# A change to a kernel

A Trainium2 kernel in raw Bass. Each change is traced through the code before it is run; then its result is given, and at the end why.

## The inputs

From the reference program:

~~~python
D_MODEL = 1024
BATCH = 1
SEQ = 512
DEPTH = 2
N_EVEN = (DEPTH + 1) // 2
N_ODD = DEPTH // 2
EPS = 1e-6
S5_WIDTH = D_MODEL // 2
S5_GROUP = 16
S5_GROUPS = S5_WIDTH // S5_GROUP
S5_STATE = 64
HG_WIDTH = D_MODEL - S5_WIDTH
HG_HEAD_DIM = 128
HG_HEADS = HG_WIDTH // HG_HEAD_DIM
HG_CHUNK = 32
EVEN_IN = S5_WIDTH + 4 * HG_WIDTH
HEAD_DIM = 64
N_Q_HEADS = D_MODEL // HEAD_DIM
N_KV_HEADS = max(1, N_Q_HEADS // 8)
GQA_GROUP = N_Q_HEADS // N_KV_HEADS
Q_WIDTH = N_Q_HEADS * HEAD_DIM
KV_WIDTH = N_KV_HEADS * HEAD_DIM
WINDOW = 128
ATT_BLOCK = 128
N_GROUPS = 4
EXPERTS_PER_GROUP = 4
N_EXPERTS = N_GROUPS * EXPERTS_PER_GROUP
TOP_K = 2
D_EXPERT = D_MODEL // 4
kernel_name = "hybrid_s5_hgrn2_swa_hmoe"
~~~

The reference program's inputs, by name, type and shape:

~~~text
x: float32 [1, 512, 1024]
even_mix_norm: float32 [1, 1024]
even_in_proj: float32 [1, 1024, 2560]
s5_lambda_re: float32 [1, 32, 64]
s5_lambda_im: float32 [1, 32, 64]
s5_log_step: float32 [1, 32]
s5_b_re: float32 [1, 32, 64, 16]
s5_b_im: float32 [1, 32, 64, 16]
s5_c_re: float32 [1, 32, 16, 64]
s5_c_im: float32 [1, 32, 16, 64]
s5_d: float32 [1, 512]
s5_glu_w: float32 [1, 512, 512]
hgrn_lower_bounds: float32 [3, 512]
hgrn_o_norm: float32 [1, 128]
even_out_proj: float32 [1, 1024, 1024]
odd_mix_norm: float32 [1, 1024]
odd_wqkv: float32 [1, 1024, 1280]
odd_q_norm: float32 [1, 64]
odd_k_norm: float32 [1, 64]
odd_sinks: float32 [1, 16]
odd_out_proj: float32 [1, 1024, 1024]
moe_norm: float32 [2, 1024]
moe_router_group: float32 [2, 1024, 4]
moe_router_group_bias: float32 [2, 4]
moe_router_expert: float32 [2, 1024, 16]
moe_router_expert_bias: float32 [2, 16]
moe_w_gate: float32 [2, 16, 1024, 256]
moe_w_up: float32 [2, 16, 1024, 256]
moe_w_down: float32 [2, 16, 256, 1024]
~~~

## The kernel

This version passes the check below. Parts that the changes do not touch are left out, as marked.

~~~python
import math
import concourse.bass as bass
from concourse import mybir
from contextlib import ExitStack
P = 128
SEQ, D = 512, 1024
TT, KD = SEQ // P, D // P
S5W, PAIRS = 512, 16
HEADS, CH = 4, 32
NCHUNK = SEQ // CH
NQ, HD, WIN = 16, 64, 128
QW = NQ * HD
NG, EPG = 4, 4
NE = NG * EPG
FE = D // 4
SLOT = 2048
RING = 6
IN_SLOTS, GLU_SLOTS, OUT_SLOTS, EXP_SLOTS, QKV_SLOTS = 10, 1, 4, 3, 5
GLU0 = IN_SLOTS
OUT0 = GLU0 + GLU_SLOTS
EXP0 = [OUT0 + OUT_SLOTS]
QKV0 = EXP0[0] + NE * EXP_SLOTS
OUT1 = QKV0 + QKV_SLOTS
EXP0.append(OUT1 + OUT_SLOTS)
N_SLOTS = EXP0[1] + NE * EXP_SLOTS
CAP = P
OVER = SEQ - CAP
OVER_TILES = NE * (OVER // P)
EPS = 1e-6
def columns(widths):
    at, out = 0, {}
    for name, w in widths:
        out[name] = (at, at + w)
        at += w
    return out, at
CONST, N_CONST = columns([("ident", 128), ("time", 512), ("dist_first", 256), ("dist", 256), ("chunk_causal", 128),
                          ("chunk_reset", 512), ("before", 128), ("ones", 128), ("iota4", 4), ("row_of", 16),
                          ("slope", NQ)])
PARAM, N_PARAM = columns([("gain0", KD), ("gain1", KD), ("gain2", KD), ("gain3", KD), ("router0", KD * 20),
# ... lines 40 to 42 left out
MAGIC = 1.5 * 2.0 ** 23
MAGIC12 = 1.5 * 2.0 ** 11
TWO_PI = 6.283185
def trunk(nc, x_d, stream_d, cread_d, const_d, param_d, out_d):
    f32, i32 = mybir.dt.float32, mybir.dt.int32
    ALU, ACT, AX = mybir.AluOpType, mybir.ActivationFunctionType, mybir.AxisListType
    ctx = ExitStack()
    with ctx:
        def sb(name, n, dt=f32):
            return ctx.enter_context(nc.sbuf_tensor(name, [P, n], dt))
        def sem(name):
            return ctx.enter_context(nc.semaphore(name))
# ... lines 55 to 57 left out
        small, arena = sb("small", 1064), sb("arena", 23552)
        rows32, over32 = sb("rows32", 32, i32), sb("over32", 2 * NE * (OVER // P), i32)
        row_now, flag32 = sb("row_now", 4, i32), sb("flag32", 2, i32)
        PS = ctx.enter_context(nc.psum_tensor("PS", [P, 8, 512], f32))
        def cut(t, at, *dims):
            n = math.prod(dims)
            v = t[:, at:at + n]
            if len(dims) == 2:
                v = v.rearrange("p (a b) -> p a b", b=dims[1])
            if len(dims) == 3:
                v = v.rearrange("p (a b c) -> p a b c", b=dims[1], c=dims[2])
            return v
        def con(name):
            return const[:, CONST[name][0]:CONST[name][1]]
        def par(name):
            return param[:, PARAM[name][0]:PARAM[name][1]]
        x, xs, hT = cut(x_t, 0, TT, D), cut(xs_t, 0, TT, D), cut(hT_t, 0, KD, SEQ)
        ident = con("ident")
        rows_d = nc.dram_tensor("rows", [SEQ, D], f32)
        made_d = nc.dram_tensor("made", [2 * SEQ + 1, D], f32)
        uT = cut(arena, 0, 4, 512)
        BT = cut(arena, 2048, 2, 4, 128)
# ... lines 80 to 113 left out
        def ro(*dims):
            v = cut(arena, at_route[0], *dims)
            at_route[0] += math.prod(dims)
            return v
# ... lines 118 to 124 left out
        def sm(*dims):
            v = cut(small, at[0], *dims)
            at[0] += math.prod(dims)
            return v
        eps_t, half_pi, magic_t = sm(1), sm(1), sm(1)
        ssq, std, rstd = sm(TT), sm(TT), sm(TT)
        mag, turn, turn_hi, turn_lo = sm(PAIRS), sm(PAIRS), sm(PAIRS), sm(PAIRS)
        s5tmp = [sm(PAIRS) for _ in range(8)]
        step_t, sin1, cos1 = sm(PAIRS), sm(PAIRS), sm(PAIRS)
        lbmax, lbexp, lb, one_lb = sm(HEADS), sm(3, HEADS), sm(HEADS), sm(HEADS)
# ... lines 135 to 146 left out
        const_in, param_in, cread_in = sem("const_in"), sem("param_in"), sem("cread_in")
# ... lines 148 to 152 left out
        turned_psum, hT_done = sem("turned_psum"), sem("hT_done")
        turn_done, trig_done, bexp_done, bT_psum, bT_done = (sem("turn_done"), sem("trig_done"), sem("bexp_done"),
                                                             sem("bT_psum"), sem("bT_done"))
        lbsub, lbexped = sem("lbsub"), sem("lbexped")
# ... lines 157 to 189 left out
        def slot(i):
            return ring[:, (i % RING) * SLOT:(i % RING + 1) * SLOT]
        def if_over(engine, layer, body):
            engine.wait_ge(flag_set, layer + 1)
            count = engine.value_load(flag32[0:1, 0:1], min_val=0, max_val=2 * SEQ)
            with engine.If(count > 0):
                body(over[layer])
        def k512(i):
            return slot(i).rearrange("p (k n) -> p k n", n=512)
        @block.sync
        def _(sp):
            for tt in range(TT):
                sp.dma_start(x[:, tt, :], x_d[tt * P:(tt + 1) * P, :]).then_inc(x_in[tt], 16)
            for j in range(RING):
                sp.dma_start(slot(j), stream_d[j, :, :]).then_inc(slot_full[j], 16)
            with sp.Fori(1, N_SLOTS // RING) as i:
                for j in range(RING):
                    sp.wait_ge(slot_free, i * RING + (j - RING + 1))
                    sp.dma_start(slot(j), stream_d[bass.ds(i * RING + j, 1), :, :].rearrange("a p n -> (a p) n"))\
                        .then_inc(slot_full[j], 16)
            for tt in range(TT):
                sp.wait_ge(x_out, tt + 1)
                sp.dma_start(out_d[tt * P:(tt + 1) * P, :], x[:, tt, :]).then_inc(out_done, 16)
            sp.wait_ge(out_done, 16 * TT)
        @block.gpsimd
        def _(pool):
# ... lines 216 to 236 left out
            nc.gpsimd.tensor_tensor(cut(arena, 13312, 16, 128), cut(arena, 13312, 16, 128),
                                    par("o_gain").unsqueeze(1).to_broadcast([P, 16, 128]), ALU.mult).then_inc(hg_zero, 1)
            def send_rows(layer):
                pool.wait_ge(mix_psum, 8 * layer + 1)
                nc.gpsimd.memset(arena[:, 0:2048], 0.0)
                for tt in range(TT):
                    pool.wait_ge(rstd_done, TT * (2 * layer + 1) + tt + 1)
                    nc.gpsimd.tensor_scalar(xs[:, tt, :], x[:, tt, :], rstd[:, tt:tt + 1], None, ALU.mult)
                    pool.drain()
                    pool.dma_start(rows_d[tt * P:(tt + 1) * P, :], xs[:, tt, :]).then_inc(rows_in, 16)
            def fetch(j, index):
                return pool.indirect_dma_start(xrow[j], None, rows_d[:, :], bass.IndirectOffsetOnAxis(index, 0),
                                               bounds_check=SEQ - 1, oob_is_err=False)
            def store(j, index):
                return pool.indirect_dma_start(made_d[:, :], bass.IndirectOffsetOnAxis(index, 0), yrow[j], None,
                                               bounds_check=2 * SEQ, oob_is_err=False)
# ... lines 253 to 256 left out
                def fetch_rows(e):
                    if e >= 2:
                        pool.wait_ge(xT_psum, 2 * (layer * NE + e - 1))
                    fetch(e % 2, rows32[:, NE + e:NE + e + 1]).then_inc(got_row[e % 2], 16)
# ... lines 261 to 297 left out
            nc.gpsimd.memset(vpad, 0.0).then_inc(at_zero, 1)
            for u in range(8):
                pool.wait_ge(m_done, 2 * (u + 1))
                pr = probs[u % 2]
                nc.gpsimd.tensor_tensor(pr, pr, asum[u % 2].unsqueeze(2).to_broadcast([P, 8, 256]), ALU.mult)\
                    .then_inc(p_norm, 1)
            experts(1)
            experts_over(1)
        @block.scalar
        def _(act):
            act.dma_start(param[:, :], param_d).then_inc(param_in, 16)
            act.dma_start(const[:, :], const_d).then_inc(const_in, 16)
            act.dma_start(arena[:, 3072:7168], cread_d).then_inc(cread_in, 16)
            def deviation(occ, tt):
                act.activation(xs[:, tt, :], x[:, tt, :], ACT.Square, accum_out=ssq[:, tt:tt + 1])
                act.drain()
                act.activation(std[:, tt:tt + 1], ssq[:, tt:tt + 1], ACT.Sqrt, bias=eps_t, scale=1.0 / D).then_inc(std_done, 1)
            def norm(occ):
                for tt in range(TT + 1):
                    if tt < TT:
                        if occ == 0:
                            act.wait_ge(x_in[tt], 16)
                        else:
                            act.wait_ge(layer_done, tt + 1)
                        deviation(occ, tt)
                    if tt >= 1:
                        act.wait_ge(rstd_done, TT * occ + tt)
                        act.activation(xs[:, tt - 1, :], x[:, tt - 1, :], ACT.Copy, scale=rstd[:, tt - 1:tt]).then_inc(xs_done, 1)
            def token_turns(layer):
                for tt in range(TT + 1):
                    if tt < TT:
                        act.wait_ge(mix_done, 8 * layer + 2 * (tt + 1))
                        deviation(2 * layer + 1, tt)
                    if tt >= 1:
                        c = TT * layer + tt - 1
                        act.wait_ge(tok_psum, 2 * c + 1)
                        if tt >= 3:
                            act.wait_ge(logit_psum, c - 1)
                        act.activation(tokT[(tt - 1) % 2][:, 0:4, :], PS[:, 0, :].rearrange("p (a b) -> p a b", b=128),
                                       ACT.Copy).then_inc(tok_even, 1)
            act.wait_ge(consts_set, 3)
            act.wait_ge(turn_done, 1)
            act.activation(sin1, turn, ACT.Sin, scale=TWO_PI)
            act.activation(cos1, turn, ACT.Abs)
            act.drain()
            act.activation(cos1, cos1, ACT.Sin, scale=-TWO_PI, bias=half_pi).then_inc(trig_done, 1)
            act.wait_ge(lbsub, 1)
            act.activation(lbexp, lbexp, ACT.Exp).then_inc(lbexped, 1)
            norm(0)
            for cb in range(4):
                act.wait_ge(u_psum, cb + 1)
                act.activation(uT[:, cb, :], PS[:, 2 + cb % 2, :], ACT.Copy).then_inc(u_done, 1)
            def phase(i):
                if i >= 3:
                    act.wait_ge(out_prod, i - 2)
                act.activation(nsinT[i % 3], con("time"), ACT.Identity, scale=turn[:, i:i + 1], bias=magic_t)
                act.activation(cosT[i % 3], con("time"), ACT.Copy, scale=turn_hi[:, i:i + 1]).then_inc(phase_raw, 1)
            def table(i):
                act.wait_ge(phase_done, i + 1)
                act.activation(nsinT[i % 3], cosT[i % 3], ACT.Sin, scale=-TWO_PI)
                act.drain()
                act.activation(cosT[i % 3], cosT[i % 3], ACT.Abs)
                act.drain()
                act.activation(cosT[i % 3], cosT[i % 3], ACT.Sin, scale=-TWO_PI, bias=half_pi).then_inc(table_done, 1)
            act.wait_ge(turned_psum, 2 * TT)
            phase(0)
            phase(1)
            table(0)
            for i in range(PAIRS):
                if i + 2 < PAIRS:
                    phase(i + 2)
                act.wait_ge(proj_psum, i + 1)
                dst = (fT, qT0, v_tm, g_tm)[i // 4][:, i % 4, :]
                act.activation(dst, PS[:, 6 + i % 2, :], ACT.Silu if i // 4 in (1, 3) else ACT.Copy).then_inc(proj_done, 1)
                if i + 1 < PAIRS:
                    table(i + 1)
            act.activation(fT, fT, ACT.Sigmoid).then_inc(hg_act, 1)
            act.wait_ge(hg_dve, 1)
            act.activation(fT, fT, ACT.Ln).then_inc(hg_act, 1)
            act.wait_ge(hg_dve, 3)
            act.activation(qe1, ke2, ACT.Exp).then_inc(hg_act, 1)
            act.drain()
            act.activation(ke2, ke2, ACT.Exp, scale=-1.0).then_inc(hg_act, 1)
            act.activation(ke3, ke3, ACT.Exp).then_inc(hg_act, 1)
            act.activation(decay, fT.rearrange("p h (c j) -> p h c j", j=CH)[:, :, :, CH - 1], ACT.Exp)
            act.drain()
            act.activation(fT, fT, ACT.Exp).then_inc(hg_act, 1)
            for h in range(HEADS):
# ... lines 386 to 410 left out
                def silu(n):
                    act.wait_ge(gu_psum, n + 1)
                    act.activation(gate_s, PS[:, 2, 0:FE], ACT.Silu).then_inc(silu_done, 1)
                def rows(j, n, held):
                    act.wait_ge(y_psum2, n + 1)
                    if held is not None:
                        act.wait_ge(stored[j], held)
                    act.activation(yrow[j], PS[:, 4:6, :].rearrange("p a b -> p (a b)"), ACT.Copy).then_inc(yrow_done, 1)
# ... lines 419 to 430 left out
            def experts_over(layer):
                def body(s):
                    with act.Fori(0, OVER_TILES) as q:
                        act.wait_ge(s["gate_up"], q + 1)
                        act.activation(gate_s, PS[:, 2, 0:FE], ACT.Silu).then_inc(s["silu"], 1)
                        act.wait_ge(s["y_psum"], q + 1)
                        act.activation(yrow[0], PS[:, 4:6, :].rearrange("p a b -> p (a b)"), ACT.Copy).then_inc(s["yrow"], 1)
                    act.wait_ge(s["stored"], 16 * OVER_TILES)
                if_over(act, layer, body)
            def load_made(layer):
                for j in range(2):
                    act.wait_ge(stored[j], 16 * (NE // 2) * (layer + 1))
                for tt in range(TT):
                    act.dma_start(back[:, tt, :, :], made_d[1 + 2 * P * tt:1 + 2 * P * (tt + 1), :]
                                  .rearrange("(p a) d -> p a d", a=2)).then_inc(back_in[tt], 16)
# ... lines 446 to 448 left out
            load_made(0)
            norm(2)
            act.wait_ge(at_zero, 1)
            for tt in range(TT):
# ... lines 453 to 483 left out
        def _(dve):
            V = nc.vector
            def tt_(out, a, b, op):
                return V.tensor_tensor(out, a, b, op)
            def ts(out, a, s1, op0, s2=None, op1=None):
                return V.tensor_scalar(out, a, s1, s2, op0, op1) if op1 is not None else V.tensor_scalar(out, a, s1, None, op0)
            def stt(out, a, s, b, op0, op1):
                return V.scalar_tensor_tensor(out, a, s, b, op0, op1)
            def exact_exp(out, z, k, r, n):
                ts(r, z, -87.0, ALU.max, 88.0, ALU.min)
                dve.drain()
                ts(k, r, math.log2(math.e), ALU.mult, MAGIC, ALU.add)
                dve.drain()
                ts(k, k, MAGIC, ALU.subtract)
                dve.drain()
                stt(r, k, -0.693359375, r, ALU.mult, ALU.add)
                dve.drain()
                stt(r, k, 2.12194440e-4, r, ALU.mult, ALU.add)
                dve.drain()
                ts(out, r, 1.0 / 5040, ALU.mult)
                for c in (1.0 / 720, 1.0 / 120, 1.0 / 24, 1.0 / 6, 0.5, 1.0):
                    dve.drain()
                    stt(out, out, c, r, ALU.add, ALU.mult)
                dve.drain()
                ts(r, k, 127.0, ALU.add, 8388608.0, ALU.mult)
                dve.drain()
                V.tensor_copy(k.bitcast(i32), r)
                dve.drain()
                stt(out, out, 1.0, k, ALU.add, ALU.mult)
                dve.drain()
            def inverse(occ, tt):
                dve.wait_ge(std_done, TT * occ + tt + 1)
                V.reciprocal(rstd[:, tt:tt + 1], std[:, tt:tt + 1]).then_inc(rstd_done, 1)
            def scaled(mixer, tt):
                for b in range(2):
                    dve.wait_ge(turned_psum, 2 * (TT * mixer + tt) + b + 1)
                    tt_(hT[:, 4 * b:4 * b + 4, tt * 128:tt * 128 + 128], PS[:, b, :].rearrange("p (a b) -> p a b", b=128),
                        par(f"gain{2 * mixer}")[:, 4 * b:4 * b + 4].unsqueeze(2).to_broadcast([P, 4, 128]), ALU.mult)\
                        .then_inc(hT_done, 1)
            dve.wait_ge(param_in, 16)
            lr, li = par("lam_re"), par("lam_im")
            t0, t1, t2, t3, t4, t5, t6, t7 = s5tmp
            exact_exp(step_t, par("log_step"), t0, t1, PAIRS)
            tt_(t2, lr, step_t, ALU.mult)
            tt_(t3, li, step_t, ALU.mult)
            dve.drain()
            exact_exp(mag, t2, t0, t1, PAIRS)
            ts(t3, t3, 1.0 / (2 * math.pi), ALU.mult)
            dve.drain()
            ts(t0, t3, MAGIC, ALU.add)
            dve.drain()
            ts(t0, t0, MAGIC, ALU.subtract)
            dve.drain()
# ... lines 537 to 548 left out
            V.reciprocal(t0, t0)
            raw = par("bounds").rearrange("p (a b) -> p a b", b=HEADS)
            tt_(lbmax, raw[:, 0, :], raw[:, 1, :], ALU.max)
            dve.drain()
            tt_(lbmax, lbmax, raw[:, 2, :], ALU.max)
            dve.drain()
            tt_(lbexp, raw, lbmax.unsqueeze(1).to_broadcast([P, 3, HEADS]), ALU.subtract).then_inc(lbsub, 1)
            dve.wait_ge(trig_done, 1)
            tt_(t2, mag, cos1, ALU.mult)
# ... lines 558 to 564 left out
            tt_(t7, t2, li, ALU.mult)
            dve.drain()
            tt_(t4, t4, t5, ALU.add)
            tt_(t6, t6, t7, ALU.subtract)
            dve.drain()
            tt_(t4, t4, t0, ALU.mult)
            tt_(t6, t6, t0, ALU.mult)
            dve.drain()
            br = par("b_re").rearrange("p (a b) -> p a b", b=32)
            bi = par("b_im").rearrange("p (a b) -> p a b", b=32)
            z_re = t4.unsqueeze(2).to_broadcast([P, PAIRS, 32])
            z_im = t6.unsqueeze(2).to_broadcast([P, PAIRS, 32])
            w = [cut(arena, 19456 + 512 * i, PAIRS, 32) for i in range(4)]
            tt_(w[0], br, z_re, ALU.mult)
            tt_(w[1], bi, z_im, ALU.mult)
            tt_(w[2], bi, z_re, ALU.mult)
            tt_(w[3], br, z_im, ALU.mult)
            dve.drain()
            tt_(w[0], w[0], w[1], ALU.subtract)
            tt_(w[2], w[2], w[3], ALU.add).then_inc(bexp_done, 1)
            dve.wait_ge(lbexped, 1)
            tt_(lb, lbexp[:, 0, :], lbexp[:, 1, :], ALU.add)
            dve.drain()
            tt_(lb, lb, lbexp[:, 2, :], ALU.add)
            dve.drain()
            V.reciprocal(lb, lb)
            dve.drain()
            tt_(lb, lb, lbexp[:, 0, :], ALU.mult)
            dve.drain()
            ts(one_lb, lb, -1.0, ALU.mult, 1.0, ALU.add)
            dve.wait_ge(bT_psum, 1)
            V.tensor_copy(BT, PS[:, 6:8, :].rearrange("p a (b c) -> p a b c", c=128)).then_inc(bT_done, 1)
            for tt in range(TT + 1):
                if tt < TT:
                    inverse(0, tt)
                if tt >= 1:
                    scaled(0, tt - 1)
            for layer in range(2):
                w = par(f"router{layer}").rearrange("p (k n) -> p k n", n=20)
                tt_(w, w, par(f"gain{2 * layer + 1}").unsqueeze(2).to_broadcast([P, KD, 20]), ALU.mult)
            def phase(i):
                c, ns = cosT[i % 3], nsinT[i % 3]
                dve.wait_ge(phase_raw, i + 1)
                stt(c, ns, MAGIC, c, ALU.subtract, ALU.subtract)
                dve.drain()
                stt(c, con("time"), turn_lo[:, i:i + 1], c, ALU.mult, ALU.subtract)
                dve.drain()
                ts(c, c, 0.5, ALU.min, -0.5, ALU.max).then_inc(phase_done, 1)
            def products_in(i):
                c, ns = cosT[i % 3], nsinT[i % 3]
                re, im = PS[:, 2 * (i % 2), :], PS[:, 2 * (i % 2) + 1, :]
                dve.wait_ge(table_done, i + 1)
                dve.wait_ge(bu_done, i + 1)
                if i >= 1:
                    dve.wait_ge(zin_done, i)
                tt_(prod_in[0], re, c, ALU.mult)
                tt_(prod_in[1], im, ns, ALU.mult)
                tt_(prod_in[2], im, c, ALU.mult)
                tt_(prod_in[3], re, ns, ALU.mult).then_inc(prod_done, 1)
# ... lines 624 to 636 left out
            def skip(b):
                dve.wait_ge(y_used, 4 * (b + 1))
                stt(catT[:, b, :], uT[:, b, :], par("d_skip")[:, b:b + 1], PS[:, 4 + b % 2, :], ALU.mult, ALU.add)\
                    .then_inc(y_sum, 1)
            phase(0)
            phase(1)
            products_in(0)
            for i in range(PAIRS):
# ... lines 645 to 648 left out
                scan_and_products(i)
                if i % 4 == 2 and i > 4:
                    skip(i // 4 - 1)
            skip(3)
            dve.wait_ge(hg_act, 1)
            tt_(fT, fT, one_lb.unsqueeze(2).to_broadcast([P, HEADS, 512]), ALU.mult)
            dve.drain()
            tt_(fT, fT, lb.unsqueeze(2).to_broadcast([P, HEADS, 512]), ALU.add)
            dve.drain()
            ts(keep_k, fT, -1.0, ALU.mult, 1.0, ALU.add).then_inc(hg_dve, 1)
# ... lines 659 to 677 left out
            def masked(h):
                if h >= 2:
                    dve.wait_ge(o_psum, h - 1)
                for blk in range(4):
                    ins = tt_(diag4(h, blk), qT0[:, h, blk * 128:blk * 128 + 128].rearrange("p (c j) -> p c j", j=CH),
                              fT[:, h, blk * 128:blk * 128 + 128].rearrange("p (c j) -> p c j", j=CH), ALU.mult)
                ins.then_inc(qm_done, 1)
# ... lines 685 to 705 left out
            o16 = cut(hT_t, 0, 16, 128)
            tt_(o16, o16, ostd.unsqueeze(2).to_broadcast([P, 16, 128]), ALU.mult)
            dve.drain()
            dve.wait_ge(hg_zero, 3)
# ... lines 710 to 717 left out
            def residual(layer):
                def second_half(tt):
                    c = TT * layer + tt
                    dve.wait_ge(tok_psum, 2 * c + 2)
                    if tt >= 2:
                        dve.wait_ge(logit_psum, c - 1)
                    V.tensor_copy(tokT[tt % 2][:, 4:8, :], PS[:, 1, :].rearrange("p (a b) -> p a b", b=128)).then_inc(tok_odd, 1)
                def logits(tt):
                    dve.wait_ge(logit_psum, TT * layer + tt + 1)
                    stt(logit[:, 5 * tt:5 * tt + 5, :], PS[:, 2 + tt % 2, 0:20].rearrange("p (a b) -> p a b", b=4),
                        rstd[:, tt:tt + 1], par(f"bias{layer}").rearrange("p (a b) -> p a b", b=4), ALU.mult, ALU.add)\
                        .then_inc(logit_read, 1)
                for tt in range(TT + 2):
                    if tt < TT:
                        for n in (2 * tt, 2 * tt + 1):
                            dve.wait_ge(mix_psum, 8 * layer + n + 1)
                            xv = x[:, tt, (n % 2) * 512:(n % 2) * 512 + 512]
                            tt_(xv, xv, PS[:, 4 + n % 4, :], ALU.add).then_inc(mix_done, 1)
                        inverse(2 * layer + 1, tt)
                    if 1 <= tt <= TT:
                        second_half(tt - 1)
                    if tt >= 2:
                        logits(tt - 2)
            def list_rows(into):
                ts(absent, PS[:, 3, 128:144], 0.5, ALU.is_lt, 2.0e6, ALU.mult)
                dve.drain()
                return tt_(into, absent.unsqueeze(1).to_broadcast([P, 2, 16]),
                           PS[:, 3, 128:160].rearrange("p (o e) -> p o e", o=2), ALU.add)
            def hot_ranks():
                return tt_(rank_hot, con("time")[:, 0:128].unsqueeze(1).to_broadcast([P, 2 * TT, 128]),
                           ranks.unsqueeze(2).to_broadcast([P, 2 * TT, 128]), ALU.is_equal)
            def route(layer):
                def first_max(values, n, most, place, scratch, hot):
                    iota = con("iota4").unsqueeze(1).to_broadcast([P, n, 4])
                    V.reduce_max(most, values, AX.X)
                    dve.drain()
                    tt_(scratch, values, most.unsqueeze(2).to_broadcast([P, n, 4]), ALU.is_lt)
                    dve.drain()
                    stt(scratch, scratch, 64.0, iota, ALU.mult, ALU.add)
                    dve.drain()
                    V.tensor_reduce(place, scratch, AX.X, ALU.min)
                    dve.drain()
                    tt_(hot, iota, place.unsqueeze(2).to_broadcast([P, n, 4]), ALU.is_equal)
                    dve.drain()
                def tiles5(v):
                    return v.rearrange("p (t g) e -> p t g e", g=5)
                def tiles4(v):
                    return v.rearrange("p (t g) e -> p t g e", g=4)
# ... lines 766 to 809 left out
                def turn_rows(j, n):
                    for b in range(2):
                        dve.wait_ge(xT_psum, n * 2 + (b + 1))
                        tt_(xT[j][:, 4 * b:4 * b + 4, :], PS[:, b, :].rearrange("p (a b) -> p a b", b=128),
                            par(f"gain{2 * layer + 1}")[:, 4 * b:4 * b + 4].unsqueeze(2).to_broadcast([P, 4, 128]),
                            ALU.mult).then_inc(xT_done, 1)
                def gated(n):
                    dve.wait_ge(silu_done, n + 1)
                    tt_(hid, gate_s, PS[:, 2, FE:2 * FE], ALU.mult).then_inc(hid_done, 1)
                def turned_hidden(n):
                    dve.wait_ge(hidT_psum, n + 1)
                    V.tensor_copy(hidT, PS[:, 3, 0:256].rearrange("p (a b) -> p a b", b=128)).then_inc(hidT_done, 1)
# ... lines 822 to 833 left out
            def experts_over(layer):
                def body(s):
# ... lines 836 to 842 left out
                    with dve.Fori(0, OVER_TILES) as q:
                        dve.wait_ge(s["xT_psum"], q + 1)
                        for b in range(2):
                            ins = tt_(xT[0][:, 4 * b:4 * b + 4, :], PS[:, b, :].rearrange("p (a b) -> p a b", b=128),
                                      par(f"gain{2 * layer + 1}")[:, 4 * b:4 * b + 4].unsqueeze(2).to_broadcast([P, 4, 128]),
                                      ALU.mult)
                        ins.then_inc(s["xT"], 1)
# ... lines 850 to 854 left out
            def combine(layer, tt):
                dve.wait_ge(back_in[tt], 16 * (layer + 1))
                for a in range(2):
                    ins = stt(x[:, tt, :], back[:, tt, a, :], w_pair[:, tt, a:a + 1], x[:, tt, :], ALU.mult, ALU.add)
                    if a == 0:
                        dve.drain()
                ins.then_inc(x_out if layer else layer_done, 1)
# ... lines 862 to 865 left out
            for tt in range(TT):
                combine(0, tt)
                if tt >= 1:
                    inverse(2, tt - 1)
                if tt == 2:
                    scaled(1, 0)
            inverse(2, TT - 1)
            for tt in range(1, TT):
                scaled(1, tt)
            ts(kq_gain, par("q_gain"), HD ** -0.5, ALU.mult)
            for tt in range(TT):
                b = 2 + 3 * (tt % 2)
# ... lines 878 to 883 left out
                tt_(qv, PS[:, b:b + 2, :].rearrange("p a (c d) -> p (a c) d", d=HD),
                    qstd[:, 0:16].unsqueeze(2).to_broadcast([P, 16, HD]), ALU.mult)
                kv = kn[:, tt, :].rearrange("p (a b) -> p a b", b=HD)
                tt_(kv, PS[:, b + 2, 0:128].rearrange("p (c d) -> p c d", d=HD),
                    qstd[:, 16:18].unsqueeze(2).to_broadcast([P, 2, HD]), ALU.mult)
                dve.drain()
                tt_(qv, qv, kq_gain.unsqueeze(1).to_broadcast([P, 16, HD]), ALU.mult)
                tt_(kv, kv, par("k_gain").unsqueeze(1).to_broadcast([P, 2, HD]), ALU.mult).then_inc(qkn_done, 1)
            dve.wait_ge(at_zero, 1)
            for j in range(9):
# ... lines 894 to 896 left out
            def biased(u):
                n, jq = u // 2, u % 2
                pr = probs[u % 2]
                if u >= 2:
                    dve.wait_ge(pt_psum, 4 * (u - 1))
                table = con("dist_first") if n == 0 else con("dist")
                for t in range(2):
                    dve.wait_ge(s_psum, 2 * u + t + 1)
                    for j in (2 * t, 2 * t + 1):
                        for kv in range(2):
                            head = 8 * kv + 4 * jq + j
                            ins = stt(pr[:, 2 * j + kv, :], table, con("slope")[:, head:head + 1],
                                      PS[:, 5 * t + kv, (j % 2) * 256:(j % 2) * 256 + 256], ALU.mult, ALU.add)
                    ins.then_inc(s_biased, 1)
                dve.drain()
                sink = par("sinks").rearrange("p (v q j) -> p q j v", v=2, q=2)[:, jq, :, :]
                m = am[u % 2]
                V.reduce_max(m, pr, AX.X)
# ... lines 915 to 921 left out
            def summed(u):
                dve.wait_ge(p_exp, u + 1)
                tt_(asum[u % 2], aes[u % 2], ane[u % 2], ALU.add)
                dve.drain()
                V.reciprocal(asum[u % 2], asum[u % 2]).then_inc(m_done, 1)
            def turned(u):
                for b in range(4):
                    dve.wait_ge(pt_psum, 4 * u + b + 1)
                    if b == 0 and u >= 2:
                        dve.wait_ge(att_psum, u - 1)
                    V.tensor_copy(probsT[u % 2][:, b, :], PS[:, 2 + b % 2, :]).then_inc(pt_done, 1)
# ... lines 933 to 947 left out
        def _(pe):
            mm = nc.tensor.matmul
            T = nc.tensor.transpose
            def full(i):
                pe.wait_ge(slot_full[i % RING], 16 * (i // RING + 1))
            pending = [0]
            def give(ins):
                if pending[0]:
                    ins.then_inc(slot_free, pending[0])
                    pending[0] = 0
            def turn_tile(mixer, tt):
                c = TT * mixer + tt
                pe.wait_ge(xs_done, c + 1)
                for b in range(2):
                    if c >= 1:
                        pe.wait_ge(hT_done, 2 * c + b - 1)
                    for k in range(4):
                        at = (4 * b + k) * 128
                        ins = T(PS[:, b, k * 128:k * 128 + 128], xs[:, tt, at:at + 128], ident)
                        if b == 0 and k == 0:
                            give(ins)
                    ins.then_inc(turned_psum, 1)
            pe.wait_ge(const_in, 16)
            pe.wait_ge(bexp_done, 1)
            for ri in range(2):
                for b in range(4):
                    src = arena[:, 19456 + 1024 * ri + 128 * b:19456 + 1024 * ri + 128 * (b + 1)]
                    ins = T(PS[:, 6 + ri, b * 128:b * 128 + 128], src, ident)
            ins.then_inc(bT_psum, 1)
            for tt in range(TT):
                turn_tile(0, tt)
            pe.wait_ge(hT_done, 2 * TT)
            full(0)
            full(1)
            for cb in range(4):
                if cb >= 2:
                    pe.wait_ge(u_done, cb - 1)
                for k in range(KD):
                    ins = mm(PS[:, 2 + cb % 2, :], k512(k // 4)[:, k % 4, cb * 128:cb * 128 + 128], hT[:, k, :],
                             start=k == 0, stop=k == KD - 1)
                    if cb == 3 and k == 3:
                        ins.then_inc(slot_free, 1)
                ins.then_inc(u_psum, 1)
            pending[0] = 1
            def proj(i):
                s = 2 * (1 + i // 4)
                if i % 4 == 0:
                    full(s)
                    full(s + 1)
                if i == 0:
                    pe.wait_ge(bT_done, 1)
                if i >= 2:
                    pe.wait_ge(proj_done, i - 1)
                for k in range(KD):
                    w, h = k512(s + k // 4)[:, k % 4, :], hT[:, k, :]
                    lhsT, rhs = (w, h) if i < 8 else (h, w)
                    m = slice((i % 4) * 128, (i % 4) * 128 + 128)
                    ins = mm(PS[:, 6 + i % 2, :], lhsT[:, m], rhs, start=k == 0, stop=k == KD - 1)
                    if i % 4 == 3 and k == 3:
                        ins.then_inc(slot_free, 1)
                    elif k == 0:
                        give(ins)
                ins.then_inc(proj_psum, 1)
                if i % 4 == 3:
                    pending[0] = 1
            def inputs(i):
                b, q, s = i // 4, i % 4, i % 2
                if i >= 2:
                    pe.wait_ge(prod_done, i - 1)
                rows = slice(32 * q, 32 * q + 32)
                for ri in range(2):
                    ins = mm(PS[:, 2 * s + ri, :], BT[rows, ri, b, :], uT[rows, b, :], start=True, stop=True,
                             tile_position=(32 * q, 0))
                    if ri == 0:
                        give(ins)
                ins.then_inc(bu_done, 1)
            def readout(i):
                b = i // 4
                pe.wait_ge(ab_done, i + 1)
                if i % 4 == 0 and b >= 2:
                    pe.wait_ge(y_sum, b - 1)
                q = prod_out[i % 2]
                mm(PS[:, 4 + b % 2, :], Cx[:, 0, i, :], q[0], start=i % 4 == 0, stop=False)
                mm(PS[:, 4 + b % 2, :], Cx[:, 1, i, :], q[2], start=False, stop=i % 4 == 3).then_inc(y_used, 1)
            pe.wait_ge(u_done, 4)
            pe.wait_ge(cread_in, 16)
            inputs(0)
            inputs(1)
            for i in range(PAIRS):
                proj(i)
                if i >= 1:
                    readout(i - 1)
                if i + 2 < PAIRS:
                    inputs(i + 2)
            readout(PAIRS - 1)
            def head_scores(h):
                if h == 0:
                    pe.wait_ge(hg_dve, 5)
# ... lines 1046 to 1055 left out
                for blk in range(4):
                    m = slice(blk * 128, blk * 128 + 128)
                    ins = T(PS[:, 2, m], ke3[:, h, m], ident)
                ins.then_inc(ktr_psum, 1)
            def head_increments(h):
                pe.wait_ge(ktm_done, h + 1)
                if h >= 1:
                    pe.wait_ge(st_done, h)
                for c in range(NCHUNK - 1):
                    r = slice(32 * (c % 4), 32 * (c % 4) + 32)
                    ins = mm(PS[:, 3 + c % 4, (c // 4) * 128:(c // 4) * 128 + 128], ke3_tm[h % 2][r, c // 4, :],
                             v_tm[r, c // 4, h * 128:h * 128 + 128], start=True, stop=True, tile_position=(32 * (c % 4), 0))
                ins.then_inc(inc_psum, 1)
# ... lines 1069 to 1100 left out
            for h in range(HEADS):
# ... lines 1102 to 1104 left out
                for blk in range(4):
                    m = slice(blk * 128, blk * 128 + 128)
                    ins = T(PS[:, 2 + h % 2, m], o_all[:, h, m], ident)
                    if blk == 0:
                        give(ins)
                ins.then_inc(otr_psum, 1)
            def out_proj(layer, lhs, first):
                def turn_tokens(tt):
                    c = TT * layer + tt
                    pe.wait_ge(mix_done, 2 * c + 2)
                    for b in range(2):
                        if c >= 1:
                            pe.wait_ge((tok_even, tok_odd)[b], c)
                        for k in range(4):
                            at = (4 * b + k) * 128
                            ins = T(PS[:, b, k * 128:k * 128 + 128], x[:, tt, at:at + 128], ident)
                            if b == 0 and k == 0:
                                give(ins)
                        ins.then_inc(tok_psum, 1)
                def logits(tt):
                    w = par(f"router{layer}").rearrange("p (k n) -> p k n", n=20)
                    pe.wait_ge(tok_even, TT * layer + tt + 1)
                    pe.wait_ge(tok_odd, TT * layer + tt + 1)
                    if TT * layer + tt >= 2:
                        pe.wait_ge(logit_read, TT * layer + tt - 1)
                    for k in range(KD):
                        ins = mm(PS[:, 2 + tt % 2, 0:20], tokT[tt % 2][:, k, :], w[:, k, :], start=k == 0, stop=k == KD - 1)
                    ins.then_inc(logit_psum, 1)
                for tt in range(TT + 2):
                    if tt < TT:
                        for n in (2 * tt, 2 * tt + 1):
                            if n >= 4:
                                pe.wait_ge(mix_done, 8 * layer + n - 3)
                            for k in range(KD):
                                if n == 0 and k % 2 == 0:
                                    full(first + k // 2)
                                w = slot(first + k // 2).rearrange("p (k n) -> p k n", n=D)
                                ins = mm(PS[:, 4 + n % 4, :], lhs[:, k, tt * 128:tt * 128 + 128],
                                         w[:, k % 2, (n % 2) * 512:(n % 2) * 512 + 512], start=k == 0, stop=k == KD - 1)
                                if n == 7 and k % 2 == 1 and k < KD - 1:
                                    ins.then_inc(slot_free, 1)
                            ins.then_inc(mix_psum, 1)
# ... lines 1147 to 1152 left out
            def route(layer):
                pe.wait_ge(mask_done, layer + 1)
                mm(PS[:, 3, 0:64], con("before"), taken.rearrange("p t e -> p (t e)"), start=True, stop=False)
                for t in range(TT - 1):
                    ins = mm(PS[:, 3, 16 * (t + 1):64].rearrange("p (t e) -> p t e", e=16), con("ones"),
                             taken[:, t:t + 1, :].to_broadcast([P, TT - 1 - t, 16]), start=False, stop=t == TT - 2)
                ins.then_inc(rank_psum, 1)
                pe.wait_ge(hot_done, layer + 1)
                lists().then_inc(list_psum, 1)
                pe.wait_ge(flags_done, layer + 1)
                mm(PS[:, 2, 0:1], con("ones"), flag_f, start=True, stop=True).then_inc(flag_psum, 1)
            def lists():
                for n in range(2 * TT):
                    ins = mm(PS[:, 3, 128:160], rank_hot[:, n, :], row_values[:, n, :], start=n == 0, stop=n == 2 * TT - 1)
                return ins
            def experts(layer):
                base, s0 = layer * NE, EXP0[layer]
                def row_turns(j, n, got):
                    pe.wait_ge(got_row[j], got)
                    if not isinstance(n, int) or n >= 1:
                        pe.wait_ge(xT_done, n * 2)
                    for b in range(2):
                        for k in range(4):
                            ins = T(PS[:, b, k * 128:k * 128 + 128], xrow[j][:, (4 * b + k) * 128:(4 * b + k) * 128 + 128], ident)
                            if b == 0 and k == 0:
                                give(ins)
                        ins.then_inc(xT_psum, 1)
# ... lines 1180 to 1192 left out
                def hid_turns(n):
                    pe.wait_ge(hid_done, n + 1)
                    if not isinstance(n, int) or n >= 1:
                        pe.wait_ge(hidT_done, n)
                    for k in range(2):
                        ins = T(PS[:, 3, k * 128:k * 128 + 128], hid[:, k * 128:k * 128 + 128], ident)
                        if k == 0:
                            give(ins)
                    ins.then_inc(hidT_psum, 1)
# ... lines 1202 to 1215 left out
                def step(j, n, it, more=True):
                    hid_turns(n)
                    gate_up(1 - j, n + 1, it, s0 + 3 * j + 2)
                    if more:
                        row_turns(j, n + 2, (it + (base // 2 + 2)) * 16)
                    down(j, n, it, s0 + 3 * j + 4)
# ... lines 1222 to 1299 left out
            def att_scores(u):
                n, jq = u // 2, u % 2
                for t in range(2):
                    if u >= 1:
                        pe.wait_ge(s_biased, 2 * u + t - 1)
                    for j in (2 * t, 2 * t + 1):
                        for kv in range(2):
                            d = slice(64 * kv, 64 * kv + 64)
                            ins = mm(PS[:, 5 * t + kv, (j % 2) * 256:(j % 2) * 256 + 256],
                                     qT1[d, 4 * jq + j, n * 128:n * 128 + 128], kT1[d, n * 128:n * 128 + 256],
                                     start=True, stop=True, tile_position=(64 * kv, 0))
                    ins.then_inc(s_psum, 1)
# ... lines 1312 to 1338 left out
    def rows(w, k):
        return w.reshape(k, P, -1).transpose(1, 0, 2)
    stream = np.zeros((N_SLOTS, P, SLOT), np.float32)
    def put(at, w):
        w = w.reshape(P, -1)
        for s in range(w.shape[1] // SLOT):
            stream[at + s] = w[:, s * SLOT:(s + 1) * SLOT]
# ... lines 1346 to 1356 left out
    for layer in range(2):
# ... lines 1358 to 1363 left out
    def setp(name, v):
        a, b = PARAM[name]
        param[:, a:b] = v.reshape(P, -1) if v.ndim > 1 else v[None, :]
    for n, g in enumerate((f["even_mix_norm"][0], f["moe_norm"][0], f["odd_mix_norm"][0], f["moe_norm"][1])):
        setp(f"gain{n}", g.reshape(KD, P).T)
    for layer in range(2):
# ... lines 1370 to 1388 left out
    for ri, name in enumerate(("s5_c_re", "s5_c_im")):
# ... lines 1390 to 1395 left out
    def setc(name, v):
        a, b = CONST[name]
        const[:, a:b] = v
# ... lines 1399 to 1416 left out
def kernel(**inputs):
# ... lines 1418 to 1422 left out
    for name, a in laid_out(inputs).items():
        arrays[name] = np.ascontiguousarray(a)
        args.append(nc.dram_tensor(name, a.shape, mybir.dt.from_np(a.dtype), kind="ExternalInput").ap())
    out = nc.dram_tensor("out", [SEQ, D], mybir.dt.float32, kind="ExternalOutput").ap()
# ... lines 1427 to 1430 left out
~~~

## The check

Each version is built for the chip and then run in the instruction-level simulator with its race detector on. The run must end, and the outputs must be finite and agree with the reference within bounds. A version can fail by a data race, a semaphore race, a deadlock, NaN or inf, wrong values, a read of memory that it has not written, or a refusal by the build. The simulator fills memory that was never written with NaN and refuses most reads of bytes that still belong to an earlier tile. The race detector takes semaphore waits and drains, with what follows from them, as order. Queue order serves between TensorE's matmuls and transposes, except in the row-tile case below; on another engine it does not order a compute instruction's write after an earlier compute instruction's read, whatever the distance. It also counts as data races, when nothing orders them, two engines on one PSUM bank and 32-partition quadrant, reads included; two matmuls from different row tiles of one tiling mode into one bank and quadrant; and two Pool instructions in which different Q7 cores both read or both write the same 16 partitions, the cores being counted from each operand's start partition. A wait on an engine's compute instruction covers its earlier compute instructions. Most reads of SBUF or PSUM bytes last written under another tensor's name are refused, padding included.

## Change 1, to the kernel above

~~~diff
--- before.py
+++ after.py
@@ -307,7 +307,6 @@
         def _(act):
             act.dma_start(param[:, :], param_d).then_inc(param_in, 16)
             act.dma_start(const[:, :], const_d).then_inc(const_in, 16)
-            act.dma_start(arena[:, 3072:7168], cread_d).then_inc(cread_in, 16)
             def deviation(occ, tt):
                 act.activation(xs[:, tt, :], x[:, tt, :], ACT.Square, accum_out=ssq[:, tt:tt + 1])
                 act.drain()
@@ -336,6 +335,8 @@
                         act.activation(tokT[(tt - 1) % 2][:, 0:4, :], PS[:, 0, :].rearrange("p (a b) -> p a b", b=128),
                                        ACT.Copy).then_inc(tok_even, 1)
             act.wait_ge(consts_set, 3)
+            norm(0)
+            act.dma_start(arena[:, 3072:7168], cread_d).then_inc(cread_in, 16)
             act.wait_ge(turn_done, 1)
             act.activation(sin1, turn, ACT.Sin, scale=TWO_PI)
             act.activation(cos1, turn, ACT.Abs)
@@ -343,7 +344,6 @@
             act.activation(cos1, cos1, ACT.Sin, scale=-TWO_PI, bias=half_pi).then_inc(trig_done, 1)
             act.wait_ge(lbsub, 1)
             act.activation(lbexp, lbexp, ACT.Exp).then_inc(lbexped, 1)
-            norm(0)
             for cb in range(4):
                 act.wait_ge(u_psum, cb + 1)
                 act.activation(uT[:, cb, :], PS[:, 2 + cb % 2, :], ACT.Copy).then_inc(u_done, 1)
@@ -366,11 +366,11 @@
             for i in range(PAIRS):
                 if i + 2 < PAIRS:
                     phase(i + 2)
+                if i + 1 < PAIRS:
+                    table(i + 1)
                 act.wait_ge(proj_psum, i + 1)
                 dst = (fT, qT0, v_tm, g_tm)[i // 4][:, i % 4, :]
                 act.activation(dst, PS[:, 6 + i % 2, :], ACT.Silu if i // 4 in (1, 3) else ACT.Copy).then_inc(proj_done, 1)
-                if i + 1 < PAIRS:
-                    table(i + 1)
             act.activation(fT, fT, ACT.Sigmoid).then_inc(hg_act, 1)
             act.wait_ge(hg_dve, 1)
             act.activation(fT, fT, ACT.Ln).then_inc(hg_act, 1)
@@ -521,6 +521,14 @@
                         par(f"gain{2 * mixer}")[:, 4 * b:4 * b + 4].unsqueeze(2).to_broadcast([P, 4, 128]), ALU.mult)\
                         .then_inc(hT_done, 1)
             dve.wait_ge(param_in, 16)
+            for tt in range(TT + 1):
+                if tt < TT:
+                    inverse(0, tt)
+                if tt >= 1:
+                    scaled(0, tt - 1)
+            for layer in range(2):
+                w = par(f"router{layer}").rearrange("p (k n) -> p k n", n=20)
+                tt_(w, w, par(f"gain{2 * layer + 1}").unsqueeze(2).to_broadcast([P, KD, 20]), ALU.mult)
             lr, li = par("lam_re"), par("lam_im")
             t0, t1, t2, t3, t4, t5, t6, t7 = s5tmp
             exact_exp(step_t, par("log_step"), t0, t1, PAIRS)
@@ -594,14 +602,6 @@
             ts(one_lb, lb, -1.0, ALU.mult, 1.0, ALU.add)
             dve.wait_ge(bT_psum, 1)
             V.tensor_copy(BT, PS[:, 6:8, :].rearrange("p a (b c) -> p a b c", c=128)).then_inc(bT_done, 1)
-            for tt in range(TT + 1):
-                if tt < TT:
-                    inverse(0, tt)
-                if tt >= 1:
-                    scaled(0, tt - 1)
-            for layer in range(2):
-                w = par(f"router{layer}").rearrange("p (k n) -> p k n", n=20)
-                tt_(w, w, par(f"gain{2 * layer + 1}").unsqueeze(2).to_broadcast([P, KD, 20]), ALU.mult)
             def phase(i):
                 c, ns = cosT[i % 3], nsinT[i % 3]
                 dve.wait_ge(phase_raw, i + 1)
@@ -968,12 +968,6 @@
                             give(ins)
                     ins.then_inc(turned_psum, 1)
             pe.wait_ge(const_in, 16)
-            pe.wait_ge(bexp_done, 1)
-            for ri in range(2):
-                for b in range(4):
-                    src = arena[:, 19456 + 1024 * ri + 128 * b:19456 + 1024 * ri + 128 * (b + 1)]
-                    ins = T(PS[:, 6 + ri, b * 128:b * 128 + 128], src, ident)
-            ins.then_inc(bT_psum, 1)
             for tt in range(TT):
                 turn_tile(0, tt)
             pe.wait_ge(hT_done, 2 * TT)
@@ -989,6 +983,14 @@
                         ins.then_inc(slot_free, 1)
                 ins.then_inc(u_psum, 1)
             pending[0] = 1
+            pe.wait_ge(bexp_done, 1)
+            for ri in range(2):
+                for b in range(4):
+                    src = arena[:, 19456 + 1024 * ri + 128 * b:19456 + 1024 * ri + 128 * (b + 1)]
+                    ins = T(PS[:, 6 + ri, b * 128:b * 128 + 128], src, ident)
+                    if b == 0 and ri == 0:
+                        give(ins)
+            ins.then_inc(bT_psum, 1)
             def proj(i):
                 s = 2 * (1 + i // 4)
                 if i % 4 == 0:
~~~

### Trace

1. Hunks in order.
 - ACT: the `cread_d` DMA into `arena[:, 3072:7168]` leaves the queue head.
 - ACT: `norm(0)` and that DMA now follow `consts_set`, ahead of the trig block. The old `norm(0)` is removed.
 - ACT: in the PAIRS loop `table(i + 1)` moves ahead of the PSUM evacuation of `proj(i)` (banks 6, 7).
 - DVE: `inverse(0)`/`scaled(0)` and the router scaling move up to just after `param_in`, and leave their place after the BT copy.
 - PE: the eight `bT` transposes (`arena` 19456 on, into PS banks 6, 7, `bexp_done`, `bT_psum`) move behind the `u` matmuls and gain a `give`.

2. Does the new front part hang? For tt=0, ACT waits `x_in[0]` and increments `std_done` to 1. DVE `inverse(0, 0)` raises `rstd_done` to 1. ACT scales at tt=1, raising `xs_done` to 1. PE turns tile 0 to `turned_psum` 2, and DVE `scaled(0, 0)` answers with `hT_done` 2. Tile 3 ends with `hT_done` 8. DVE asks for nothing else here, and `param_in` covers `gain0` and the routers. The producer of `consts_set` is left out; the printed DVE lines before this point do not increment it. The chain runs.

3. Does the middle hang? PE at cb=2 needs `u_done` 1, which ACT gives after `turn_done` and `lbsub`. DVE reaches both without any PE wait. After `bexp_done` and `lbexped` DVE waits `bT_psum`, which PE gives after cb=3. Nothing here waits in a circle.

4. Is `give` balanced? cb==3, k==3 increments `slot_free` once, and `pending[0] = 1` is then spent by the first transpose instead of by `inputs(0)`. The total is unchanged. The Trainium skill's TensorE page says matmuls start and complete in program order, so the slot's last reader is finished by then.

5. Banks 6, 7: the transposes write them, DVE copies them out, and `proj(0)` writes bank 6 only after `if i == 0: pe.wait_ge(bT_done, 1)`. The `u` matmuls use banks 2, 3, disjoint from these. The banks are guarded.

6. The Cx load: PE keeps `pe.wait_ge(cread_in, 16)` before `inputs(0)`, and ACT issues the DMA before it needs any `u_psum`. The target 3072 to 7168 lies outside uT (0 to 2048) and BT (2048 to 3072).

7. ACT's swapped `table(i + 1)`: at i=0 it needs `phase_done` 2, which DVE's `phase(0)`, `phase(1)` give up front. In a middle trip, i=5, it needs `phase(6)`; the order around `scan_and_products` is partly left out. PE's `proj(5)` needs `proj_done` 4, already behind ACT, so PE can move on one trip ahead. At i=15 there is no table. The printed lines show no cycle.

8. Who orders the BT write before its first read? The write is DVE's `V.tensor_copy(BT, PS[:, 6:8, :]...)...then_inc(bT_done, 1)`. The first read is not in `proj` but in `inputs(0)`: `mm(..., BT[rows, ri, b, :], uT[rows, b, :], ...)`. PE's sequence is: transposes with `bT_psum`, then `pe.wait_ge(u_done, 4)`, `pe.wait_ge(cread_in, 16)`, `inputs(0)`, `inputs(1)`, and only then `proj(0)` with its `bT_done` wait.

9. Before the change, `pe.wait_ge(hT_done, 2 * TT)` covered it: `scaled(0, ...)` stood after the BT copy on DVE, so `hT_done` 8 implied the copy. Now `scaled` precedes the copy, and `hT_done` 8 implies nothing about it.

10. Can another wait cover it? `u_done` 4 comes from ACT, whose DVE waits here are `rstd_done`, `turn_done` and `lbsub`, all raised before the copy. `cread_in` is a DMA issued after `norm(0)`. `prod_done` is waited only for `i >= 2`. `slot_full` concerns the stream. The copy itself cannot start until `bT_psum`, after which PE heads straight to `inputs(0)`. So DVE writes arena 2048 to 3072 while PE may read it, unordered.

11. A further removed cover: ACT's `turned_psum` 8 used to imply that the `bT` transposes were done before `phase(0)` writes cosT/nsinT. Whether those alias arena 19456 on is left out, so this stays open.

12. Weighing: the unordered pair BT write (DVE) against BT read (PE, `inputs(0)` and `inputs(1)`) holds on every schedule. If PE arrives first, it would also read unwritten NaN bytes, as a consequence of the same missing order. The forecast is a data race on BT.

Verdict before the run: it fails with a data race (chance of passing: 4 in 100).

### Result

The version failed with a data race.

~~~text
RaceCondition: Single-core race (core 0)
WRITE(arena) without proper synchronization with prior op READ(arena) which is DVE instruction #77, but this WRITE is only synchronized with DVE instructions through #60.
Prior Instruction I-1737 : DVE TensorTensor out=[dt.float32@arena_set+20480:[[23552, 128], [1, 512]]] in=[dt.float32@arena_set+20480:[[23552, 128], [1, 512]], dt.float32@arena_set+20992:[[23552, 128], [1, 512]]] op=AluOpType.add  update:S[bexp_done]++1
Current Instruction I-998 : ACT Activation wait:S[turned_psum]>=8 out=[dt.float32@arena_set+20992:[[23552, 128], [1, 512]]] in=[dt.float32@const_set+128:[[2084, 128], [1, 512]], dt.float32@small_set+2:[[1064, 128], [1, 1]], dt.float32@small_set+31:[[1064, 128], [1, 1]], 0] func=ActivationFunctionType.Identity 
~~~

## Trying a fix

Step 11 left this pair open; the message settles the overlap. DVE #77 adds `w[2]` (19456 + 1024 = 20480) and `w[3]` (19456 + 1536 = 20992) and raises `bexp_done`. I-998, the `Identity` of ACT's `phase(0)`, writes `nsinT` at 20992 and is ordered only through DVE #60. Moving the transposes behind the turns on PE emptied `turned_psum` 8 of `bexp_done`. ACT must follow both the add and PE's reads: `bT_psum` supplies these and still follows every turn, so it replaces that wait, where `bexp_done` would omit the transposes. Moving `scaled(0, ...)` ahead of the copy on DVE left `inputs(0)` unordered after the `BT` copy, steps 8 to 10; PE needs `bT_done` before it.

~~~diff
--- before.py
+++ after.py
@@ -360,5 +360,5 @@
                 act.drain()
                 act.activation(cosT[i % 3], cosT[i % 3], ACT.Sin, scale=-TWO_PI, bias=half_pi).then_inc(table_done, 1)
-            act.wait_ge(turned_psum, 2 * TT)
+            act.wait_ge(bT_psum, 1)
             phase(0)
             phase(1)
@@ -1034,4 +1034,5 @@
             pe.wait_ge(u_done, 4)
             pe.wait_ge(cread_in, 16)
+            pe.wait_ge(bT_done, 1)
             inputs(0)
             inputs(1)
~~~

`bT_psum` 1 follows `bexp_done` and all eight transposes, so ACT's table writes come after every use of the `w` area. `bT_done` 1 puts `inputs(0)` after the `BT` copy. PE raises `bT_psum` without needing `phase(0)`, and DVE copies without PE's next work, so no circle forms. No count changes. What remains is the left-out code: another area that relied on `hT_done`, or the moved `table`, may still show a fault. Chance of passing: 85 in 100.

The patched version passed the check.

The pass bears out the cause: ACT now follows the add, and PE's first read follows the copy. That cures the fault (not run on a chip) and keeps the moves; neither line was tested alone. "ACT must follow both" is more than the message shows: PE's reads end at 20992, and any other overlap rests on left-out cuts. A `bexp_done` wait there would order the reported pair, but it was not run, and whether it is enough depends on where the left-out lines place `cosT`, which `phase(0)` also writes.

## Why change 1 failed

The rule is the message's: an overwrite from another engine needs a wait that covers the earlier read, directly or through other waits. Before the change, `pe.wait_ge(bexp_done, 1)` stood ahead of the tile turns, so the turns' semaphore carried DVE's add to ACT. The Trainium skill's architecture page calls unsynced concurrent access to the same memory a real hazard, so a chip could get a corrupted `w[2]` if ACT arrived first (not run).

The trace in hindsight. The outcome was forecast, but on another pair than the reported one. Step 11 raised the true place and left it open, because `nsinT` is cut in left-out lines; it named the `bT` transposes there, where the message names DVE's add.

Step 3 is false: "DVE reaches both without any PE wait". `scaled(0, ...)` now comes first and waits on PE's `turned_psum` eight times, 1 to 8; step 2 shows those are met. Step 12's forecast, "a data race on BT", was not the pair reported.

The BT race of steps 8 to 10 stands in the failing version's code, but no run reported it. The patched version lacks it: `pe.wait_ge(bT_done, 1)` now precedes `inputs(0)`, which makes the same wait in `proj(0)` redundant.

To carry over. When work is moved ahead of a wait or of other work on one engine, list every semaphore whose value used to imply that wait or work, and check each access on other engines that relied on it, whether a first read or a reuse of the bytes, scratch aliases included.
